# A change to a kernel

A Trainium2 kernel in raw Bass. Each change is traced through the code before it is run; then its result is given, and at the end why.

## The inputs

From the reference program:

~~~python
D_MODEL = 1024
BATCH = 1
SEQ = 512
DEPTH = 1
CHUNK = 64
RET_HEADS = 4
RET_QK_DIM = 256
RET_V_DIM = 256
RET_QK = RET_HEADS * RET_QK_DIM
RET_V = RET_HEADS * RET_V_DIM
POOL_WINDOWS = (2, 4, 8, 16)
POOL_GROUPS = 4
POOL_GROUP_DIM = 256
POOL_WIDTH = POOL_GROUPS * POOL_GROUP_DIM
N_BRANCH = 2
IN_WIDTH = 2 * RET_QK + 2 * RET_V + POOL_WIDTH + N_BRANCH * D_MODEL
D_FF = 2816
ROPE_BASE = 10000.0
NORM_EPS = 1e-6
FFN_RES_WEIGHT = 0.5
D_MIX = D_MODEL
D_CONV = D_MIX // 2
CONV_GROUPS = 8
CONV_GROUP_DIM = D_CONV // CONV_GROUPS
CONV_WIDTH = 3
GDN_HEADS = 4
GDN_HEAD_DIM = (D_MIX - D_CONV) // GDN_HEADS
GDN_WIDTH = GDN_HEADS * GDN_HEAD_DIM
GDN_CONV_WIDTH = 4
GDN_CHUNK = 64
D_IN_PROJ = 3 * D_CONV + 4 * GDN_WIDTH + 2 * GDN_HEADS
_drawn_inputs = setup_inputs
def setup_inputs(seed=0):
    out = dict(first_inputs(seed))
    for name, value in second_inputs(seed + 1).items():
        if name != "x":
            out[name + "_2"] = value
    return out
def setup_inputs(seed=0):
    import zlib
    import numpy as np
    out = dict(_drawn_inputs(seed))
    spreads = {}
    factors = {'norm_ffn1': 3.792,
     'norm_mix': 2.679,
     'gate_bias': 8.0,
     'pool_scale': 4.948,
     'norm_ffn2': 5.662,
     'gdn_dt_bias_2': 64.0,
     'gdn_out_norm_2': 3.844,
     'ffn2_norm_2': 3.477,
     'gdn_A_log_2': 8.0}
    for name, (base, spread) in spreads.items():
        noise = np.random.default_rng([zlib.crc32(name.encode()), seed]).standard_normal(out[name].shape)
        drawn = base * np.exp(spread * noise) if base else spread * noise
        out[name] = __import__('jax').numpy.asarray(drawn.astype(out[name].dtype))
    for name, factor in factors.items():
        out[name] = (out[name] * factor).astype(out[name].dtype)
    return out
~~~

## The kernel

This version passes the check below. Parts that the changes do not touch are left out, as marked.

~~~python
from contextlib import ExitStack
import numpy as np
import concourse.bass as bass
from concourse import mybir
F32 = mybir.dt.float32
F32R = mybir.dt.float32r
ALU = mybir.AluOpType
ACT = mybir.ActivationFunctionType
P = 128
S = 512
D = 1024
KD = D // P
# ... lines 13 to 15 left out
NT = S // P
HEADS = 4
# ... lines 18 to 21 left out
SLOTS = 4
LIMIT = 211968
LEAD = 2
# ... lines 25 to 38 left out
MIX2 = 28
def _plan():
    plan = {}
# ... lines 42 to 61 stand in the diff
                put(at, "first", 2 * pair, k)
            if k > 1:
                put(at, "second", 2 * pair + 1, k - 1)
# ... lines 65 to 72 stand in the diff
    for i in range(4):
        put(4 * (15 + 3 * i) + 1, "conv_square", i)
# ... lines 75 to 84 stand in the diff
NV = 0
for _name, _n2 in [("norm_ffn1", 8), ("norm_mix", 8), ("gate_bias", 16), ("pool_scale", 8), ("norm_ffn2", 8),
                   ("norm_final", 8), ("ffn1_norm_2", 8), ("mix_norm_2", 8), ("conv_short_w_2", 12),
                   ("conv_out_norm_2", 4), ("gdn_conv_w_2", 48), ("gdn_out_norm_2", 1), ("ffn2_norm_2", 8),
                   ("final_norm_2", 8), ("A_log", 4), ("dt_bias", 4), ("w_ab", 64)]:
    VEC[_name] = NV
    NV += _n2
C_ONES, C_IDENT, C_EPS, C_ONE, C_EDGE = 0, 128, 256, 257, 258
# ... lines 93 to 96 left out
LEVELS = 7
NC2 = C_LEVEL + (LEVELS + 1) * P
def build(nc, weights, x_t, vectors, const0, const1, const2, out):
    with ExitStack() as ctx:
        top = [0]
        def sbuf_at(name, offset, shape, dt=F32):
            with ExitStack() as c:
                if offset:
                    c.enter_context(nc.sbuf_tensor(name + "_below", [P, offset // 4], F32))
                t = c.enter_context(nc.sbuf_tensor(name, [P] + list(shape), dt))
            size = 4 * int(np.prod(shape))
            top[0] = max(top[0], offset + size)
            return t, offset + (size + 31) // 32 * 32
        def sem(name):
            return ctx.enter_context(nc.semaphore(name))
        at = 0
        h, at = sbuf_at("h", at, [KD, S])
        x_hi, at = sbuf_at("x_hi", at, [KD, S], F32R)
        x_lo, at = sbuf_at("x_lo", at, [KD, S], F32R)
# ... lines 116 to 166 left out
        q_t, a = sbuf_at("q_t", a, [HEADS, S])
# ... lines 168 to 172 left out
        y_inv_t, a = sbuf_at("y_inv_t", a, [NT, HEADS, P])
        gdn_hi, _ = sbuf_at("gdn_hi", a, [HEADS, S], F32R)
        k_t, a = sbuf_at("k_t", a, [HEADS, S])
        gdn_lo, _ = sbuf_at("gdn_lo", a, [HEADS, S], F32R)
# ... lines 177 to 184 stand in the diff
        c_gate, a = sbuf_at("c_gate", a, [2, S])
        c_y, a = sbuf_at("c_y", a, [2, S])
        v_t = c_y
        state, a = sbuf_at("state", a, [HEADS, W2])
        batch_root, a = sbuf_at("batch_root", a, [48])
# ... lines 190 to 198 left out
        x_inv = [x_and_l[:, 1], x_and_l[:, 3], x_and_l2[:, 1], x_and_l2[:, 3]]
        level_m = [tile_of(tail_a, 1), lane1[:, 0]]
        level_p = [tile_of(tail_b, 1), lane1[:, 1]]
# ... lines 202 to 206 left out
        sums = ctx.enter_context(nc.psum_tensor("sums", [P, S], F32))
        mixb = [ctx.enter_context(nc.psum_tensor(f"mixb{i}", [P, S], F32)) for i in range(3)]
        ones, ident = cst[:, C_ONES:C_ONES + P], cst[:, C_IDENT:C_IDENT + P]
        eps, one = cst[:, C_EPS:C_EPS + 1], cst[:, C_ONE:C_ONE + 1]
        def vcol(name, j, n=1):
            return vec[:, VEC[name] + j:VEC[name] + j + n]
        SMALL = ["g", "beta", "z", "nz", "u", "w", "lnw", "eq", "d", "cum", "total", "e_cum", "e_left", "e_total",
                 "neg_a", "ab4"]
        def sm(name):
            i = 16 * SMALL.index(name)
            return small[:, i:i + 16]
        def per_head(name, c):
            i = 16 * SMALL.index(name) + 4 * c
            return small[:, i:i + 4].unsqueeze(2).to_broadcast([P, HEADS, P])
# ... lines 221 to 223 left out
        def bank_h(bank):
            return bank[:, :].rearrange("p (h n) -> p h n", h=HEADS)
# ... lines 226 to 276 left out
        merged_hi_done = sem("merged_hi_done")
        merged_done = sem("merged_done")
# ... lines 279 to 286 stand in the diff
        conv_done = sem("conv_done")
        conv_sig = sem("conv_sig")
        conv_act = sem("conv_act")
# ... lines 290 to 298 left out
        batch_summed = sem("batch_summed")
        batch_rooted = sem("batch_rooted")
# ... lines 301 to 304 left out
        k_copied = sem("k_copied")
# ... lines 306 to 309 left out
        p_copied = [sem(f"p_copied{i}") for i in range(2)]
        xp_done = [sem(f"xp_done{i}") for i in range(2)]
        yp_done = [sem(f"yp_done{i}") for i in range(2)]
        x_step = [sem(f"x_step{i}") for i in range(2)]
        y_step = [sem(f"y_step{i}") for i in range(2)]
# ... lines 315 to 320 left out
        l_done = sem("l_done")
        lt_turned = sem("lt_turned")
# ... lines 323 to 328 stand in the diff
        vn_copied = sem("vn_copied")
        os_done = sem("os_done")
# ... lines 331 to 335 left out
        def counter(engine, semaphore):
            count = [0]
            def step(instruction):
                count[0] += 1
                instruction.then_inc(semaphore, 1)
                engine.wait_ge(semaphore, count[0])
# ... lines 342 to 352 left out
        def _(sp):
# ... lines 354 to 360 left out
            with sp.Fori(1, NB // SLOTS) as turn:
                for slot in range(SLOTS):
                    sp.wait_ge(block_done, SLOTS * turn + (slot - SLOTS + 1))
                    sp.dma_start(w_raw[:, slot, :], weights[SLOTS * turn + slot]).then_inc(loaded[slot], 16)
# ... lines 365 to 369 left out
        def _(pe):
# ... lines 371 to 474 left out
            def take(bank, semaphore, value):
                if bank in emptied:
                    pe.wait_ge(*emptied[bank])
                emptied[bank] = (semaphore, value)
                return mixb[bank]
# ... lines 480 to 486 left out
            def batch_spread_out(i, bank):
                pe.wait_ge(batch_inverted, i // 4 + 1)
                for t in range(NT):
                    for part in (batch_hi, batch_lo):
                        r = part[:, 4 * i + t:4 * i + t + 1].to_broadcast([P, P])
                        last = pe.matmul(bank[:, t * P:(t + 1) * P], r, ident_r[:, :], start=part is batch_hi,
                                         stop=part is batch_lo)
                last.then_inc(batch_spread, 1)
            def l2_sum(i):
                if i == 0:
                    pe.wait_ge(inv_used, SUM["norm4"] + 1)
# ... lines 498 to 503 stand in the diff
                pe.wait_ge(k2_loaded, 16)
                pe.matmul(bank[:, 0:16], k2c[:, C_TRI:C_TRI + P], sm("g"), start=True, stop=True)
                pe.matmul(bank[:, 16:32], ones, sm("g"), start=True, stop=True).then_inc(ab_done, 1)
            def turn_k(hd):
                bank = take(1, k_copied, hd + 1)
# ... lines 509 to 512 left out
            def turn_v(hd):
                bank = take(2, v_copied, hd + 1)
                pe.wait_ge(conv_act, 2 * HEADS + hd + 1)
# ... lines 516 to 518 left out
            def rows(c):
# ... lines 520 to 524 left out
            def products(c):
# ... lines 526 to 533 left out
            def turn_l(c):
                l_bank, a_bank = take(0, lt_copied, c + 1), take(1, lt_copied, c + 1)
                pe.wait_ge(l_done, c + 1)
                pe.wait_ge(ld_done, 2 * c + 2)
                for hd in range(HEADS):
                    o = slice(hd * P, (hd + 1) * P)
                    pe.transpose(l_bank[:, o], x_inv[c][:, hd, :], ident)
                    last = pe.transpose(a_bank[:, o], decay_a[c][:, hd, :], ident)
# ... lines 542 to 548 stand in the diff
                else:
                    pe.wait_ge(x_step[lane], (LEVELS - 2) * (c // 2) + k - 1)
                for hd in range(HEADS):
                    last = pe.matmul(bank[:, hd * P:(hd + 1) * P], level_m[lane][:, hd, :], x_inv[c][:, hd, :],
                                     start=True, stop=True)
                last.then_inc(p_done[lane], 1)
            def second(c, k):
                lane, i = c % 2, (LEVELS - 1) * (c // 2) + k
                pe.wait_ge(p_copied[lane], i)
# ... lines 558 to 569 stand in the diff
                last.then_inc(yp_done[lane], 1)
            def read_state(c):
                t = slice(c * P, (c + 1) * P)
                bank = take(0, r_done, c + 1)
                pe.wait_ge(state_done, c + 1)
                pe.wait_ge(y_step[0], (LEVELS - 1) * (c // 2 + 1))
                pe.wait_ge(y_step[1], (LEVELS - 1) * (c // 2 + 1))
# ... lines 577 to 580 left out
            def new_values(c):
                bank = take(1, vn_copied, c + 1)
                pe.wait_ge(r_done, c + 1)
                for hd in range(HEADS):
                    last = pe.matmul(bank[:, hd * P:(hd + 1) * P], y_inv_t[:, c, hd, :], v_tk[:, c, hd, :],
                                     start=True, stop=True)
                last.then_inc(vn_done, 1)
            def outputs(c):
# ... lines 589 to 595 stand in the diff
                    pe.matmul(o_bank[:, o], v_tk[:, c, hd, :], at_t[:, c, hd, :], start=False, stop=True)
                for hd in range(HEADS):
                    last = pe.matmul(s_bank[:, hd * P:(hd + 1) * P], k_tk[:, c, hd, :], v_tk[:, c, hd, :],
# ... lines 599 to 604 left out
            def out_sum(hd):
                if hd == 0:
                    pe.wait_ge(inv_used, SUM["conv3"] + 1)
                batch_sum(2 * HEADS + hd)
# ... lines 609 to 615 stand in the diff
            pe.wait_ge(tables_loaded, 16)
            pe.wait_ge(cst_loaded, 16)
            ffn(0)
# ... lines 619 to 702 left out
            for j in range(MIX2):
                take_block(n + j)
                take_bank(a + j)
                for k in range(KD):
# ... lines 707 to 710 left out
                    if k % 2:
                        for stage, args in PLAN.get(4 * j + k // 2, ()):
                            if stage in stages:
# ... lines 714 to 732 stand in the diff
                                                                              for p in range(2)]:
                if part == 0:
# ... lines 735 to 748 left out
        def _(act):
            def split(n):
                if n < NB:
                    slot = n % SLOTS
                    act.wait_ge(loaded[slot], 16 * (n // SLOTS + 1))
                    act.activation(w_hi[:, slot, :], w_raw[:, slot, :], ACT.Copy).then_inc(hi_split, 1)
            def split_in_loop(b, turn):
                slot = b % SLOTS
                act.wait_ge(loaded[slot], 16 * turn + 16 * (b // SLOTS + 1))
                act.activation(w_hi[:, slot, :], w_raw[:, slot, :], ACT.Copy).then_inc(hi_split, 1)
            def residual(r, m):
# ... lines 760 to 770 left out
                if gain:
                    act.activation(x_hi[:, m, :], h[:, m, :], ACT.Copy, scale=vcol(gain, m)).then_inc(x_hi_done, 1)
# ... lines 773 to 855 left out
            def pooled_split(j):
                act.wait_ge(pool_out_done, j + 1)
                act.activation(pooled_hi[:, j, :], p_out[:, j % 2, :], ACT.Copy).then_inc(pooled_hi_done, 1)
# ... lines 859 to 865 left out
            for g in range(4):
                split(n + g + LEAD)
                act.wait_ge(block_done, n + g + 1)
                for m in range(2):
                    j = 2 * g + m
                    act.activation(mix_hi[:, j, :], acc[(a + j) % 4][:, :], ACT.Copy,
                                   scale=vcol("pool_scale", j)).then_inc(mix_hi_done, 1)
# ... lines 873 to 898 left out
                split(n + m + LEAD)
                residual(2, m)
# ... lines 901 to 908 stand in the diff
            step = counter(act, act_step)
            def batch_square(i, src):
                if i >= 2:
                    act.wait_ge(batch_summed, i - 1)
                act.activation(square[:, i % 2, :], src, ACT.Square).then_inc(batch_sq, 1)
            def batch_root_of(i):
                act.wait_ge(batch_summed, 4 * i + 4)
# ... lines 916 to 923 stand in the diff
                act.activation(sm("e_total"), mixb[0][:, 16:32], ACT.Exp).then_inc(ab_act, 1)
                act.wait_ge(ab_ready, 2)
                act.activation(sm("e_left"), sm("e_left"), ACT.Exp).then_inc(ab_act, 1)
            def over_tiles(bank):
                return bank[:, :].rearrange("p (c n) -> p c n", c=NT)
            def turn_k(hd):
                act.wait_ge(k_turned, hd + 1)
                act.activation(k_tk[:, :, hd, :], over_tiles(mixb[1]), ACT.Copy).then_inc(k_copied, 1)
            def turn_v(hd):
                act.wait_ge(v_turned, hd + 1)
                act.activation(v_tk[:, :, hd, :], over_tiles(mixb[2]), ACT.Copy).then_inc(v_copied, 1)
            def rows(c):
# ... lines 936 to 942 stand in the diff
                act.activation(l_t[c], bank_h(mixb[0]), ACT.Copy)
                act.activation(at_t[:, c, :, :], bank_h(mixb[1]), ACT.Copy).then_inc(lt_copied, 1)
# ... lines 945 to 951 stand in the diff
            def outputs(c):
                act.wait_ge(os_done, c + 1)
                act.activation(o_t[:, :, c * P:(c + 1) * P], bank_h(mixb[2]), ACT.Copy).then_inc(o_copied, 1)
# ... lines 955 to 959 left out
            def conv_norm(i):
                act.wait_ge(inv_used, SUM[f"conv{i}"] + 1)
                if i == 3:
                    act.wait_ge(y_step[0], 2 * (LEVELS - 1))
                act.activation(final_hi[:, i, :], c_y[:, i % 2, :], ACT.Copy).then_inc(c_hi, 1)
            def out_sum(hd):
                if hd == 0:
                    act.wait_ge(o_copied, NT)
                batch_square(2 * HEADS + hd, o_t[:, hd, :])
# ... lines 969 to 975 stand in the diff
            for j in range(MIX2):
                if j >= 2:
                    split(n + j + LEAD)
                for s in range(3):
# ... lines 980 to 995 stand in the diff
                    act.activation(sm("neg_a")[:, 0:4], vcol("A_log", 0, 4), ACT.Exp)
                    step(act.activation(sm("u"), sm("nz"), ACT.Exp))
                    act.activation(sm("w"), sm("u"), ACT.Copy, bias=1.0)
                    act.activation(sm("lnw"), sm("u"), ACT.Ln, bias=one).then_inc(ab_act, 1)
                for stage, args in PLAN.get(4 * j + 3, ()):
                    if stage in stages:
# ... lines 1002 to 1008 stand in the diff
                residual(5, m)
            ffn(3)
            take_root("norm6", 1.0 / D)
        @block.vector
        def _(dve):
            step = counter(dve, dve_step)
            def split(n):
                if n < NB:
                    slot = n % SLOTS
                    dve.wait_ge(hi_split, n + 1)
                    dve.tensor_tensor(w_lo[:, slot, :], w_raw[:, slot, :], w_hi[:, slot, :].bitcast(F32),
                                      ALU.subtract).then_inc(lo_split, 1)
            def residual(r, m):
                gain, phase, scale = NORM[r]
                if phase:
# ... lines 1024 to 1028 left out
                    dve.scalar_tensor_tensor(h[:, m, :], acc[a % 4][:, :], scale, h[:, m, :], ALU.mult,
                                             ALU.add).then_inc(drained, 1)
# ... lines 1031 to 1034 left out
                if gain:
                    dve.wait_ge(x_hi_done, KD * [0, 1, 2, 3, 4, 5][r] + m + 1)
                    dve.scalar_tensor_tensor(x_lo[:, m, :], h[:, m, :], vcol(gain, m), x_hi[:, m, :].bitcast(F32),
                                             ALU.mult, ALU.subtract).then_inc(x_done, 1)
            def split_inverse(name, r, width=4):
                step(dve.tensor_copy(inv_hi[:, 0:width], r))
                dve.tensor_tensor(inv_lo[:, 0:width], r, inv_hi[:, 0:width].bitcast(F32),
                                  ALU.subtract).then_inc(inverted, 1)
# ... lines 1043 to 1053 left out
            def ffn(f):
# ... lines 1055 to 1080 left out
                with dve.Fori(1, 2 * KF // SLOTS) as i:
                    for u in range(2):
                        for b in (2 * u, 2 * u + 1):
                            slot = (b + LEAD) % SLOTS
# ... lines 1085 to 1190 left out
            for hd in range(HEADS):
                b, o = n + 6 * hd, a + 6 * hd
                def rotate(pair):
# ... lines 1194 to 1196 left out
                    dve.wait_ge(block_done, b + 2 * pair + 2)
# ... lines 1198 to 1232 left out
                split(n + m + LEAD)
                residual(2, m)
# ... lines 1235 to 1258 stand in the diff
                step(dve.tensor_scalar(sm("eq"), sm("d"), 0.0, None, ALU.is_equal))
                dve.tensor_tensor(sm("d"), sm("d"), sm("eq"), ALU.add)
                step(dve.tensor_tensor(sm("lnw"), sm("lnw"), sm("eq"), ALU.add))
                step(dve.reciprocal(sm("d"), sm("d")))
# ... lines 1263 to 1269 left out
            def batch_root_of(i):
                o = slice(16 * i, 16 * i + 16)
                dve.wait_ge(batch_rooted, i + 1)
                step(dve.reciprocal(batch_inv[:, o], batch_root[:, o]))
                step(dve.tensor_copy(batch_hi[:, o], batch_inv[:, o]))
                dve.tensor_tensor(batch_lo[:, o], batch_inv[:, o], batch_hi[:, o].bitcast(F32),
                                  ALU.subtract).then_inc(batch_inverted, 1)
            def l2_norm(i):
# ... lines 1278 to 1282 left out
            def decays():
                dve.wait_ge(k2_loaded, 16)
                dve.wait_ge(ab_act, 2)
                dve.tensor_tensor(sm("e_left"), sm("total"), sm("cum"), ALU.subtract).then_inc(ab_ready, 1)
            def rows(c):
# ... lines 1288 to 1291 left out
            def products(c):
                dve.wait_ge(decay_ready, c + 1)
                dve.wait_ge(kk_done, c + 1)
                dve.tensor_tensor(x_inv[c], bank_h(mixb[0]), decay_e[c], ALU.mult).then_inc(ld_done, 1)
                dve.tensor_tensor(decay_a[c], bank_h(mixb[1]), decay_e[c], ALU.mult).then_inc(ld_done, 1)
            def turn_l(c):
                dve.wait_ge(lt_turned, c + 1)
                dve.wait_ge(ld_done, 2 * c + 2)
                step(dve.tensor_tensor(decay_e[c], x_inv[c], over_heads(C_LEVEL), ALU.mult))
                step(dve.tensor_tensor(x_inv[c], ident_h, decay_e[c], ALU.subtract))
                dve.wait_ge(lt_copied, c + 1)
                step(dve.tensor_tensor(decay_e[c], l_t[c], over_heads(C_LEVEL + P), ALU.mult))
                dve.tensor_tensor(y_inv_t[:, c, :, :], ident_h, decay_e[c], ALU.subtract).then_inc(x0_done, 1)
            def second(c, k):
                lane, i = c % 2, (LEVELS - 1) * (c // 2) + k
                if k == 1:
                    dve.wait_ge(x0_done, c + 1)
                else:
# ... lines 1310 to 1322 stand in the diff
            def outputs(c):
                dve.wait_ge(os_done, c + 1)
                step(dve.tensor_tensor(state[:, :, :], state[:, :, :], per_head("e_total", c), ALU.mult))
                dve.tensor_tensor(state[:, :, :], state[:, :, :], bank_h(mixb[0]), ALU.add).then_inc(state_done, 1)
            def conv_sum(i):
                invert(f"conv{i}", width=8)
            def conv_norm(i):
# ... lines 1330 to 1333 left out
                dve.tensor_tensor(final_lo[:, i, :], c_y[:, i % 2, :], final_hi[:, i, :].bitcast(F32),
                                  ALU.subtract).then_inc(c_split, 1)
            def out_lo(hd):
                dve.wait_ge(o_hi, hd + 1)
                dve.tensor_tensor(gdn_lo[:, hd, :], o_t[:, hd, :], gdn_hi[:, hd, :].bitcast(F32),
                                  ALU.subtract).then_inc(o_split, 1)
            def out_norm(hd):
                i = 2 * HEADS + hd
                dve.wait_ge(batch_spread, i + 1)
                bank = sums if hd == HEADS - 1 else mixb[hd]
                dve.scalar_tensor_tensor(o_t[:, hd, :], o_t[:, hd, :], vcol("gdn_out_norm_2", 0), bank[:, :], ALU.mult,
# ... lines 1345 to 1351 stand in the diff
            for j in range(MIX2):
                if j >= 2:
# ... lines 1354 to 1360 left out
                if j < 12:
                    if j >= 2:
                        dve.wait_ge(conv_act, j - 1)
# ... lines 1364 to 1378 left out
                elif j < 24:
                    i, u = (j - 12) // 3, (j - 12) // 3 % 2
                    if j == 12:
                        dve.wait_ge(conv_act, 12)
                    if j % 3 == 0:
                        dve.tensor_tensor(c_gate[:, u, :], bank, rstd[:, :], ALU.mult).then_inc(drained, 1)
# ... lines 1385 to 1399 left out
                    else:
                        dve.tensor_tensor(c_gate[:, u, :], bank, rstd[:, :], ALU.mult).then_inc(drained, 1)
# ... lines 1402 to 1409 left out
                for stage, args in PLAN.get(4 * j + 3, ()):
                    if stage in stages:
# ... lines 1412 to 1418 stand in the diff
                    split(n + m + LEAD)
                residual(5, m)
# ... lines 1421 to 1427 left out
        def _(pool):
            step = counter(pool, pool_step)
            def add_square(r, m):
# ... lines 1431 to 1436 left out
                else:
                    pool.wait_ge(sq_summed, i)
                    pool.tensor_tensor(sumsq[:, :], sumsq[:, :], square[:, m % 2, :], ALU.add).then_inc(sq_summed, 1)
                if r == 3:
# ... lines 1441 to 1443 left out
                    else:
                        pool.wait_ge(sq2_summed, m)
                        pool.tensor_tensor(sumsq2[:, :], sumsq2[:, :], square2[:, m % 2, :],
                                           ALU.add).then_inc(sq2_summed, 1)
            def ffn(f):
                out0 = OUT0[f"ffn{f}_in"]
                with pool.Fori(0, KF // 2) as i:
                    for u in range(2):
# ... lines 1452 to 1457 left out
                        pool.tensor_tensor(hid_lo[:, 2 * i + u, :], f_hid[:, u, :], hid_hi[:, 2 * i + u, :].bitcast(F32),
                                           ALU.subtract).then_inc(hid_done, 1)
# ... lines 1460 to 1473 left out
            for j in range(8):
# ... lines 1475 to 1486 left out
                pool.tensor_tensor(p_out[:, u, :], p_out[:, u, :], p_raw[:, u, PADP:],
                                   ALU.subtract).then_inc(pool_out_done, 1)
# ... lines 1489 to 1496 left out
            for hd in range(HEADS):
                o = a + 6 * hd
                for pair in range(2):
                    pool.wait_ge(drained, o + 2 * pair + 1)
                    pool.tensor_tensor(qk[:, 2 * pair, :], rot[:, 0, :], rot[:, 1, :], ALU.subtract).then_inc(rotated, 1)
                    pool.wait_ge(drained, o + 2 * pair + 2)
                    pool.tensor_tensor(qk[:, 2 * pair + 1, :], rot[:, 2, :], rot[:, 3, :], ALU.add).then_inc(rotated, 1)
# ... lines 1504 to 1516 left out
            def rows(c):
# ... lines 1518 to 1520 left out
            def products(c):
                pool.wait_ge(ld_done, 2 * c + 1)
                pool.tensor_tensor(x_inv[c], x_inv[c], per_head("beta", c), ALU.mult).then_inc(l_done, 1)
                t = slice(c * P, (c + 1) * P)
                pool.wait_ge(exp_done, 2 * c + 2)
# ... lines 1526 to 1535 stand in the diff
                if i > 1:
# ... lines 1537 to 1547 stand in the diff
                        if stage in stages:
                            stages[stage](*args)
                if j < 12:
# ... lines 1551 to 1554 left out
                    pool.tensor_tensor(dst, c_acc[:, j % 2, :], c_sig[:, j % 2, :], ALU.mult).then_inc(conv_act, 1)
                elif j < 24:
                    i, u = (j - 12) // 3, (j - 12) // 3 % 2
                    pool.wait_ge(drained, OUT0["gdn_qkv"] + j + 1)
                    if j % 3 == 1:
                        pool.tensor_tensor(c_raw[:, u, 4:], c_sig[:, u, :], c_gate[:, u, :], ALU.mult).then_inc(c_gated, 1)
                    elif j % 3 == 2:
# ... lines 1562 to 1566 left out
                        pool.tensor_tensor(c_y[:, u, :], c_acc[:, u, :], c_gate[:, u, :], ALU.mult).then_inc(c_prod, 1)
                else:
                    hd = j - 24
                    pool.wait_ge(z_sig, hd + 1)
                    if hd == 0:
                        for lane in range(2):
                            pool.wait_ge(y_step[lane], 2 * (LEVELS - 1))
                    pool.tensor_tensor(z_t[:, hd, :], c_acc[:, j % 2, :], c_sig[:, j % 2, :],
                                       ALU.mult).then_inc(z_ready, 1)
# ... lines 1576 to 1582 stand in the diff
def _blocks(w, order=None):
    k, m = w.shape
# ... lines 1585 to 1621 left out
def _vectors(v):
# ... lines 1623 to 1632 left out
    ab = v["w_mix_in_2"][0][:, 28 * P:]
# ... lines 1634 to 1646 left out
    for hd in range(HEADS):
# ... lines 1648 to 1673 left out
~~~

## The check

Each version is built for the chip and then run in the instruction-level simulator with its race detector on. The run must end, and the outputs must be finite and agree with the reference within bounds. A version can fail by a data race, a semaphore race, a deadlock, NaN or inf, wrong values, a read of memory that it has not written, or a refusal by the build. The simulator fills memory that was never written with NaN and refuses most reads of bytes that still belong to an earlier tile.

## Change 1, to the kernel above

~~~diff
--- before.py
+++ after.py
@@ -42,20 +42,22 @@
     def put(slot, stage, *args):
         plan.setdefault(slot, []).append((stage, args))
     for i in range(8):
-        put(4 * (i + 2) + 2, "l2_sum", i)
-    for i in range(2):
-        put(4 * (4 * i + 5) + 3, "batch_root", i)
-    for i, slot in enumerate([25, 29, 33, 37, 42, 44, 45, 47]):
+        put(4 * (i + 3) + 1, "l2_sum", i)
+    put(26, "batch_root", 0)
+    put(42, "batch_root", 1)
+    for i, slot in enumerate([29, 32, 35, 38, 44, 45, 46, 47]):
         put(slot, "l2_norm", i)
-    put(27, "decays")
-    for i, slot in enumerate([31, 39, 46, 49]):
-        put(slot, "turn_k", i)
-        put(4 * (10 + i) + (3 if i < 3 else 2), "turn_v", i)
-    for c, (rows, products, turned) in enumerate([(41, 48, 50), (43, 49, 51), (58, 62, 66), (67, 71, 75)]):
+    put(28, "decays")
+    for i in range(HEADS):
+        put([34, 40, 49, 51][i], "turn_k", i)
+        put([43, 48, 53, 55][i], "turn_v", i)
+    for c, (rows, products, turned) in enumerate([(37, 49, 52), (41, 50, 53), (58, 62, 66), (67, 70, 73)]):
         put(rows, "rows", c)
         put(products, "products", c)
         put(turned, "turn_l", c)
-    for pair, start in enumerate([54, 76]):
+    for i in range(5):
+        put([4, 5, 6, 7, 10][i], "ab", i)
+    for pair, start in enumerate([56, 75]):
         for k in range(1, 8):
             at = start + 3 * (k - 1)
             if k < 7:
@@ -65,8 +67,8 @@
             if k < 7:
                 put(at + 1, "first", 2 * pair + 1, k)
                 put(at + 2, "second", 2 * pair, k)
-    for c, slot in enumerate([77, 83, 95, 100]):
-        gap = 2 if c < 2 else 1
+    for c, slot in enumerate([75, 81, 95, 100]):
+        gap = 1 if c == 2 else 2
         put(slot, "read_state", c)
         put(slot + gap, "new_values", c)
         put(slot + 2 * gap + (c == 2), "outputs", c)
@@ -75,10 +77,10 @@
         put(4 * (15 + 3 * i) + 3, "conv_sum", i)
         put(4 * (16 + 3 * i) + 2, "conv_norm", i)
     for i in range(HEADS):
-        put(104 + i // 2, "out_sum", i)
-    put(106, "batch_root", 2)
-    for i in range(HEADS - 1):
-        put(109 + i, "out_norm", i)
+        put(106 + i // 2, "out_sum", i)
+    put(108, "batch_root", 2)
+    for i in range(2):
+        put(110 + i, "out_norm", i)
     return plan
 PLAN = _plan()
 VEC = {}
@@ -177,8 +179,7 @@
         k_tk, a = sbuf_at("k_tk", a, [NT, HEADS, W2])
         at_t, a = sbuf_at("at_t", a, [NT, HEADS, P])
         small, a = sbuf_at("small", a, [16 * 16])
-        wab_hi, a = sbuf_at("wab_hi", a, [KD, 8], F32R)
-        wab_lo, a = sbuf_at("wab_lo", a, [KD, 8], F32R)
+        w_ab, a = sbuf_at("w_ab", a, [KD, 8])
         c_raw, a = sbuf_at("c_raw", a, [2, 4 + S])
         c_acc, a = sbuf_at("c_acc", a, [2, S])
         c_sig, a = sbuf_at("c_sig", a, [2, S])
@@ -279,8 +280,8 @@
         y_ready = sem("y_ready")
         stored = sem("stored")
         ab_done = sem("ab_done")
-        wab_split = sem("wab_split")
-        wab_hi_done = sem("wab_hi_done")
+        wab_done = sem("wab_done")
+        ab_copied = sem("ab_copied")
         ab_ready = sem("ab_ready")
         ab_act = sem("ab_act")
         g_cum = sem("g_cum")
@@ -323,6 +324,7 @@
         lt_copied = sem("lt_copied")
         x0_done = sem("x0_done")
         q_dec = sem("q_dec")
+        k_dec = sem("k_dec")
         ks_done = sem("ks_done")
         r_done = sem("r_done")
         vn_done = sem("vn_done")
@@ -498,6 +500,21 @@
                 batch_sum(i)
             def l2_norm(i):
                 batch_spread_out(i, take(i % 3, batch_used, i + 1))
+            def ab(part):
+                if part == 0:
+                    take(0, ab_copied, 1)
+                    pe.wait_ge(wab_done, 1)
+                if part < 4:
+                    for k in (2 * part, 2 * part + 1):
+                        last = pe.matmul(mixb[0][0:8, :], w_ab[:, k, :], h[:, k, :], start=k == 0, stop=k == KD - 1)
+                    if part == 3:
+                        last.then_inc(ab_done, 1)
+                else:
+                    bank = take(1, ab_ready, 1)
+                    pe.wait_ge(ab_copied, 1)
+                    for t in range(NT):
+                        last = pe.transpose(bank[:, 8 * t:8 * t + 8], c_gate[0:8, 0, t * P:(t + 1) * P], ident[0:8, 0:8])
+                    last.then_inc(ab_done, 1)
             def decays():
                 bank = take(0, ab_act, 2)
                 pe.wait_ge(g_cum, 1)
@@ -542,7 +559,7 @@
                 last.then_inc(lt_turned, 1)
             def first(c, k):
                 lane, i = c % 2, (LEVELS - 1) * (c // 2) + k
-                bank = take(lane, p_copied[lane], i)
+                bank = take(2, p_copied[lane], i)
                 pe.wait_ge(m_ready[lane], i)
                 if k == 1:
                     pe.wait_ge(x0_done, c + 1)
@@ -558,12 +575,12 @@
                 if k > 1:
                     pe.wait_ge(y_step[lane], i - 1)
                 if k < LEVELS - 1:
-                    x_bank = take(2, x_step[lane], (LEVELS - 2) * (c // 2) + k)
+                    x_bank = take(0, x_step[lane], (LEVELS - 2) * (c // 2) + k)
                     for hd in range(HEADS):
                         last = pe.matmul(x_bank[:, hd * P:(hd + 1) * P], y_inv_t[:, c, hd, :], level_p[lane][:, hd, :],
                                          start=True, stop=True)
                     last.then_inc(xp_done[lane], 1)
-                y_bank = take(lane, y_step[lane], i)
+                y_bank = take(1, y_step[lane], i)
                 for hd in range(HEADS):
                     last = pe.matmul(y_bank[:, hd * P:(hd + 1) * P], level_p[lane][:, hd, :], y_inv_t[:, c, hd, :],
                                      start=True, stop=True)
@@ -589,7 +606,8 @@
                 t = slice(c * P, (c + 1) * P)
                 o_bank, s_bank = take(2, o_copied, c + 1), take(0, state_done, c + 2)
                 pe.wait_ge(vn_copied, c + 1)
-                pe.wait_ge(q_dec, 2 * c + 2)
+                pe.wait_ge(q_dec, c + 1)
+                pe.wait_ge(k_dec, c + 1)
                 for hd in range(HEADS):
                     o = slice(hd * P, (hd + 1) * P)
                     pe.matmul(o_bank[:, o], state[:, hd, :], q_t[:, hd, t], start=True, stop=False)
@@ -609,7 +627,7 @@
             def out_norm(hd):
                 i = 2 * HEADS + hd
                 batch_spread_out(i, sums if hd == HEADS - 1 else take(hd, batch_used, i + 1))
-            stages = dict(l2_sum=l2_sum, l2_norm=l2_norm, decays=decays, turn_k=turn_k, turn_v=turn_v, rows=rows,
+            stages = dict(ab=ab, l2_sum=l2_sum, l2_norm=l2_norm, decays=decays, turn_k=turn_k, turn_v=turn_v, rows=rows,
                           products=products, turn_l=turn_l, first=first, second=second, read_state=read_state,
                           new_values=new_values, outputs=outputs, conv_sum=conv_sum, conv_norm=conv_norm,
                           out_sum=out_sum, out_norm=out_norm)
@@ -714,19 +732,10 @@
                                 stages[stage](*args)
                 if j == 0:
                     token_sums("norm4", [sumsq[:, :]], sq_summed, 5 * KD)
-                    pe.wait_ge(wab_split, 1)
-                    bank = take(0, ab_ready, 1)
-                    for t in range(NT):
-                        x = slice(t * P, (t + 1) * P)
-                        o = bank[:, 8 * t:8 * t + 8]
-                        for k in range(KD):
-                            pe.matmul(o, x_hi[:, k, x], wab_hi[:, k, :], start=k == 0, stop=False)
-                            pe.matmul(o, x_lo[:, k, x], wab_hi[:, k, :], start=False, stop=False)
-                            last = pe.matmul(o, x_hi[:, k, x], wab_lo[:, k, :], start=False, stop=k == KD - 1)
-                    last.then_inc(ab_done, 1)
                 if j == 1:
                     spread_inverse("norm4")
-            out_norm(HEADS - 1)
+            for hd in range(2, HEADS):
+                out_norm(hd)
             n, a = FIRST["mix2_out"], OUT0["mix2_out"]
             pe.wait_ge(c_split, 4)
             for part, m in [(0, 0), (0, 1), (0, 2), (1, 0), (1, 1), (1, 2)] + [(p, m) for m in range(3, KD)
@@ -901,8 +910,6 @@
             ffn(1)
             ffn(2)
             n, a = FIRST["gdn_qkv"], OUT0["gdn_qkv"]
-            act.activation(wab_hi[:, :, :], vcol("w_ab", 0, 64).rearrange("p (k n) -> p k n", k=KD),
-                           ACT.Copy).then_inc(wab_hi_done, 1)
             split(n + LEAD)
             take_root("norm4", 1.0 / D)
             split(n + 1 + LEAD)
@@ -916,8 +923,12 @@
                 o = slice(16 * i, 16 * i + 16)
                 act.activation(batch_root[:, o], sums[:, o], ACT.Sqrt, scale=1.0 if i < 2 else 1.0 / W2,
                                bias=eps).then_inc(batch_rooted, 1)
+            def ab(part):
+                if part == 3:
+                    act.wait_ge(ab_done, 1)
+                    act.activation(c_gate[0:8, 0, :], mixb[0][0:8, :], ACT.Copy).then_inc(ab_copied, 1)
             def decays():
-                act.wait_ge(ab_done, 2)
+                act.wait_ge(ab_done, 3)
                 act.activation(sm("cum"), mixb[0][:, 0:16], ACT.Copy)
                 act.activation(sm("total"), mixb[0][:, 16:32], ACT.Copy)
                 act.activation(sm("e_cum"), mixb[0][:, 0:16], ACT.Exp)
@@ -936,7 +947,7 @@
                 act.wait_ge(diff_done, c + 1)
                 act.activation(decay_e[c], decay_e[c], ACT.Exp).then_inc(exp_done, 1)
                 if c >= 2:
-                    act.wait_ge(q_dec, 2 if c == 2 else 6)
+                    act.wait_ge(q_dec, 1 if c == 2 else 3)
                 act.activation(row_exp[c], bank_h(mixb[0]), ACT.Exp).then_inc(exp_done, 1)
             def turn_l(c):
                 act.wait_ge(lt_turned, c + 1)
@@ -945,7 +956,7 @@
             def first_product(c, k):
                 lane = c % 2
                 act.wait_ge(p_done[lane], (LEVELS - 1) * (c // 2) + k)
-                act.activation(level_p[lane], bank_h(mixb[lane]), ACT.Copy).then_inc(p_copied[lane], 1)
+                act.activation(level_p[lane], bank_h(mixb[2]), ACT.Copy).then_inc(p_copied[lane], 1)
             def new_values(c):
                 act.wait_ge(vn_done, c + 1)
                 act.activation(v_tk[:, c, :, :], bank_h(mixb[1]), ACT.Copy).then_inc(vn_copied, 1)
@@ -969,7 +980,7 @@
             def out_norm(hd):
                 act.wait_ge(o_gated, hd + 1)
                 act.activation(gdn_hi[:, hd, :], o_t[:, hd, :], ACT.Copy).then_inc(o_hi, 1)
-            stages = dict(batch_root=batch_root_of, decays=decays, turn_k=turn_k, turn_v=turn_v, rows=rows,
+            stages = dict(ab=ab, batch_root=batch_root_of, decays=decays, turn_k=turn_k, turn_v=turn_v, rows=rows,
                           turn_l=turn_l, first=first_product, new_values=new_values, outputs=outputs,
                           conv_square=conv_square, conv_sum=conv_sum, conv_norm=conv_norm, out_sum=out_sum,
                           out_norm=out_norm)
@@ -980,16 +991,16 @@
                     for stage, args in PLAN.get(4 * j + s, ()):
                         if stage in stages:
                             stages[stage](*args)
+                if 1 <= j <= 8:
+                    i = j - 1
+                    act.wait_ge(conv_act, j)
+                    batch_square(i, (q_t, k_t)[i % 2][:, i // 2, :])
                 if j < 12:
                     act.wait_ge(conv_done, j + 1)
                     act.activation(c_sig[:, j % 2, :], c_acc[:, j % 2, :], ACT.Sigmoid).then_inc(conv_sig, 1)
                 elif j >= 24:
                     act.wait_ge(drained, a + j + 1)
                     act.activation(c_sig[:, j % 2, :], c_acc[:, j % 2, :], ACT.Sigmoid).then_inc(z_sig, 1)
-                if 1 <= j <= 8:
-                    i = j - 1
-                    act.wait_ge(conv_act, j)
-                    batch_square(i, (q_t, k_t)[i % 2][:, i // 2, :])
                 if j == 3:
                     act.wait_ge(ab_ready, 1)
                     act.activation(sm("beta"), sm("beta"), ACT.Sigmoid)
@@ -1002,7 +1013,8 @@
                         stages[stage](*args)
             n, a = FIRST["mix2_out"], OUT0["mix2_out"]
             split(n + LEAD)
-            out_norm(HEADS - 1)
+            for hd in range(2, HEADS):
+                out_norm(hd)
             for m in range(KD):
                 if m:
                     split(n + m + LEAD)
@@ -1235,24 +1247,27 @@
             ffn(1)
             ffn(2)
             n, a = FIRST["gdn_qkv"], OUT0["gdn_qkv"]
-            dve.wait_ge(wab_hi_done, 1)
-            dve.tensor_tensor(wab_lo[:, :, :], vcol("w_ab", 0, 64).rearrange("p (k n) -> p k n", k=KD),
-                              wab_hi[:, :, :].bitcast(F32), ALU.subtract).then_inc(wab_split, 1)
+            dve.tensor_tensor(w_ab[:, :, :], vcol("w_ab", 0, 64).rearrange("p (k n) -> p k n", k=KD),
+                              vcol("mix_norm_2", 0, KD).unsqueeze(2).to_broadcast([P, KD, 8]),
+                              ALU.mult).then_inc(wab_done, 1)
             split(n + LEAD)
             invert("norm4", rtok[:, 0:4])
             split(n + 1 + LEAD)
             keep_inverse("norm4", rstd[:, :])
             dve.wait_ge(zeroed, 2)
-            dve.wait_ge(ab_done, 1)
-            ab = mixb[0][:, 0:32].rearrange("p (c n) -> p c n", c=NT)
             token = rtok[:, 0:4].unsqueeze(2).to_broadcast([P, NT, HEADS])
             def ch(name):
                 return sm(name).rearrange("p (c n) -> p c n", c=NT)
-            dve.tensor_tensor(ch("beta"), ab[:, :, 0:4], token, ALU.mult)
-            step(dve.tensor_tensor(ch("z"), ab[:, :, 4:8], token, ALU.mult))
-            step(dve.tensor_tensor(ch("z"), ch("z"),
-                                   vcol("dt_bias", 0, 4).unsqueeze(1).to_broadcast([P, NT, HEADS]), ALU.add))
-            dve.scalar_tensor_tensor(sm("nz"), sm("z"), -1.0, sm("z"), ALU.mult, ALU.min).then_inc(ab_ready, 1)
+            def ab(part):
+                if part == 4:
+                    dve.wait_ge(ab_done, 2)
+                    inputs = mixb[1][:, 0:32].rearrange("p (c n) -> p c n", c=NT)
+                    dve.tensor_tensor(ch("beta"), inputs[:, :, 0:4], token, ALU.mult)
+                    step(dve.tensor_tensor(ch("z"), inputs[:, :, 4:8], token, ALU.mult))
+                    step(dve.tensor_tensor(ch("z"), ch("z"),
+                                           vcol("dt_bias", 0, 4).unsqueeze(1).to_broadcast([P, NT, HEADS]), ALU.add))
+                    dve.scalar_tensor_tensor(sm("nz"), sm("z"), -1.0, sm("z"), ALU.mult,
+                                             ALU.min).then_inc(ab_ready, 1)
             def log_decay():
                 dve.wait_ge(ab_act, 1)
                 step(dve.tensor_scalar(sm("d"), sm("w"), -1.0, None, ALU.add))
@@ -1310,13 +1325,13 @@
                     dve.wait_ge(y_step[lane], i - 1)
                 if k < LEVELS - 1:
                     dve.wait_ge(xp_done[lane], (LEVELS - 2) * (c // 2) + k)
-                    dve.tensor_tensor(x_inv[c], x_inv[c], bank_h(mixb[2]), ALU.subtract).then_inc(x_step[lane], 1)
+                    dve.tensor_tensor(x_inv[c], x_inv[c], bank_h(mixb[0]), ALU.subtract).then_inc(x_step[lane], 1)
                 dve.wait_ge(yp_done[lane], i)
-                dve.tensor_tensor(y_inv_t[:, c, :, :], y_inv_t[:, c, :, :], bank_h(mixb[lane]),
+                dve.tensor_tensor(y_inv_t[:, c, :, :], y_inv_t[:, c, :, :], bank_h(mixb[1]),
                                   ALU.subtract).then_inc(y_step[lane], 1)
             def read_state(c):
                 dve.wait_ge(ks_done, c + 1)
-                dve.wait_ge(q_dec, 2 * NT)
+                dve.wait_ge(q_dec, NT)
                 step(dve.tensor_tensor(carry, bank_h(mixb[0]), per_head("e_cum", c), ALU.mult))
                 step(dve.tensor_tensor(v_tk[:, c, :, :], v_tk[:, c, :, :], carry, ALU.subtract))
                 dve.tensor_tensor(v_tk[:, c, :, :], v_tk[:, c, :, :], per_head("beta", c), ALU.mult).then_inc(r_done, 1)
@@ -1345,7 +1360,7 @@
                                          ALU.mult).then_inc(batch_used, 1)
                 if hd:
                     out_lo(hd - 1)
-            stages = dict(batch_root=batch_root_of, l2_norm=l2_norm, decays=decays, rows=rows, products=products,
+            stages = dict(ab=ab, batch_root=batch_root_of, l2_norm=l2_norm, decays=decays, rows=rows, products=products,
                           turn_l=turn_l, second=second, read_state=read_state, outputs=outputs, conv_sum=conv_sum,
                           conv_norm=conv_norm, out_norm=out_norm)
             dve.memset(state[:, :, :], 0.0).then_inc(state_done, 1)
@@ -1412,7 +1427,8 @@
                         stages[stage](*args)
             n, a = FIRST["mix2_out"], OUT0["mix2_out"]
             split(n + LEAD)
-            out_norm(HEADS - 1)
+            for hd in range(2, HEADS):
+                out_norm(hd)
             out_lo(HEADS - 1)
             for m in range(KD):
                 if m:
@@ -1526,10 +1542,6 @@
                 pool.wait_ge(ld_done, 2 * c + 2)
                 pool.tensor_tensor(q_t[:, :, t], q_t[:, :, t], row_exp[c],
                                    ALU.mult).then_inc(q_dec, 1)
-            def turn_l(c):
-                pool.wait_ge(ab_act, 3)
-                pool.wait_ge(k_copied, HEADS)
-                pool.tensor_tensor(k_tk[:, c, :, :], k_tk[:, c, :, :], per_head("e_left", c), ALU.mult).then_inc(q_dec, 1)
             def first(c, k):
                 lane, i = c % 2, (LEVELS - 1) * (c // 2) + k
                 pool.wait_ge(lt_copied, c + 1)
@@ -1537,11 +1549,16 @@
                     pool.wait_ge(p_done[lane], i - 1)
                 pool.tensor_tensor(level_m[lane], l_t[c], over_heads(C_LEVEL + (k + 1) * P),
                                    ALU.mult).then_inc(m_ready[lane], 1)
+                if k == 3:
+                    pool.wait_ge(ab_act, 3)
+                    pool.wait_ge(k_copied, HEADS)
+                    pool.tensor_tensor(k_tk[:, c, :, :], k_tk[:, c, :, :], per_head("e_left", c),
+                                       ALU.mult).then_inc(k_dec, 1)
             def out_norm(hd):
                 pool.wait_ge(batch_used, 2 * HEADS + hd + 1)
                 pool.wait_ge(z_ready, hd + 1)
                 pool.tensor_tensor(o_t[:, hd, :], o_t[:, hd, :], z_t[:, hd, :], ALU.mult).then_inc(o_gated, 1)
-            stages = dict(rows=rows, products=products, turn_l=turn_l, first=first, out_norm=out_norm)
+            stages = dict(rows=rows, products=products, first=first, out_norm=out_norm)
             for j in range(MIX2):
                 for s in range(3):
                     for stage, args in PLAN.get(4 * j + s, ()):
@@ -1576,7 +1593,8 @@
                 for stage, args in PLAN.get(4 * j + 3, ()):
                     if stage in stages:
                         stages[stage](*args)
-            out_norm(HEADS - 1)
+            for hd in range(2, HEADS):
+                out_norm(hd)
             for m in range(KD):
                 add_square(5, m)
             ffn(3)
~~~

### Trace

1. Hunks in order.
   - The plan moves l2_sum, batch_root, l2_norm, decays, turn_k, turn_v, rows, products and turn_l. It adds "ab" at slots 4, 5, 6, 7, 10 and starts the pairs at 56 and 75. read_state, new_values, outputs and the output norm move too.
   - `w_ab` [KD, 8] F32 replaces `wab_hi`/`wab_lo`.
   - Semaphores `wab_done`, `ab_copied`, `k_dec` are new, and `wab_split`, `wab_hi_done` go.
   - PE gains `ab` on mixb[0], mixb[1]. `first` uses mixb[2], and `second` uses mixb[0] (x) and mixb[1] (y). `outputs` waits on both `q_dec` and `k_dec`. Two output norms now follow the loop.
   - ACT gains `ab(3)`, waits `ab_done` 3 in decays, waits `q_dec` 1 or 3 in rows, and squares before its sigmoid.
   - DVE builds `w_ab`, and its beta/z work moves to `ab(4)`.
   - Pool loses turn_l, and its k_tk scaling moves to `first` at k == 3.

2. Arithmetic of `ab`. The removed code multiplied x_hi + x_lo, i.e. h times the norm gain, by the weights. The new one folds `vcol("mix_norm_2", 0, KD)` into `w_ab` and multiplies by plain `h`. The token factor is still applied in `ab(4)`. Shapes: lhsT [128, 8], rhs [128, 512], out [8, 512] fp32, exactly one bank. The transposes take [8, 128] with `ident[0:8, 0:8]` to [128, 8], four of them at columns 0 to 31. Head columns 0:4 and 4:8 keep their meaning. All operands are F32 and legal.

3. Who writes `w_ab` and `h`? DVE issues `w_ab` after ffn(2) and increments `wab_done`, and part 0 waits for 1. The residual that writes h precedes x_lo and x_done on DVE, and the j = 0 main matmuls consume x_lo, so h is complete by slot 4. The eight matmuls are one accumulation group, start only at k = 0. Main matmuls interleave in the acc banks, so no other start clears mixb[0].

4. `c_gate` as scratch: ACT writes partitions 0 to 7 after `ab_done` 1. PE transposes after `ab_copied` 1, then DVE waits `ab_done` 2. The later writer of c_gate is DVE at j = 12, on the queue that already held that wait.

5. Could the start deadlock? PE j = 1 needs only `wab_done` and reaches spread_inverse at its end. DVE then leaves keep_inverse and does j = 0 and 1. ACT j = 1 waits `conv_act` 1, which Pool supplies from ACT's j = 0 sigmoid, then `conv_done` 2, then runs ab(3). PE slot 10 (j = 2) gets `ab_copied`. DVE ab(4) gets 2 and increments `ab_ready`. ACT's j = 3 `wait_ge(ab_ready, 1)` is met. Decays makes `ab_done` 3 on PE, matching ACT's 3. Only PE increments `ab_done`.

6. Squares: ACT at j handles i = j - 1 and waits `batch_summed` j - 2, supplied by l2_sum(j - 3) at slot 4j + 1. At j = 7 that is slot 29 for l2_sum(4), which needs the square of ACT j = 5. PE meets decays at 28 first. Its producers were already due by slot 27 in the old plan, so PE does not depend on ACT's j = 7 sigmoid. At j = 3, l2_sum(0) at 13 needs the square of j = 1. No cycle. batch_root 0 at 26 follows l2_sum(3) at 25, and batch_root 1 at 42 follows l2_sum(7) at 41. Whether `batch_sum(4)` waits for the root's read of `sums` is in unprinted lines, and the old order had l2_sum(4) after root 0 as well.

7. l2_norm at 29, 32, 35, 38, 44 to 47 takes banks 0, 1, 2, 0, 1, 2, 0, 1. Key heads are normalized at 32, 38, 45, 47, before turn_k at 34, 40, 49, 51. Bank handovers go through `emptied` in PE order, so each take of a bank already in `emptied` waits for the previous reader.

8. turn_v(1) is now at 48, in j = 12, while Pool j = 11 rewrites the second half of v_t, and its wait is unprinted. If Pool stalls until turn_v(1), PE must reach slot 48 without Pool j = 11. turn_v(1) needs `conv_act` 10 (Pool j = 9), and bank 2 needs l2_norm(5), done by DVE in j = 11 before its main part. ACT's copy is at slot 48. DVE waits `conv_act` 12 only in the main part of j = 12, after products at 49 and 50, which need `decay_ready` 2 from Pool's slot 41 at the latest. It progresses.

9. c_y aliases v_t: does Pool's j = 14 write beat turn_v(2) at 53? Pool waits for the drain of j = 14. DVE does that drain after second(0, 1) at 58, which waited `xp_done` from PE, issued after 55. Ordered.

10. Inversion banks by hand. 56 first(0,1) takes bank 2. 57 first(1,1) takes bank 2 after `p_copied[0]` 1. 58 second(0,1) takes banks 0 and 1. 59 first(0,2) takes bank 2 after `p_copied[1]` 1, then second(1,1) waits `x_step[0]` 1 and `y_step[0]` 1. ACT and DVE read the same renamed banks. Overwriting level_p[0] for k = 2 waits `p_done`, which follows second(0,1) on PE; the TensorE page says matmuls complete in program order. Middle, slot 62: products(2) takes 0 and 1 after second(0,2) at 61, then first(0,3), second(1,2), the same order on DVE. Last: second(1,6) at 74 takes bank 1 only.

11. Second pair: first(2,1) and read_state(0) share slot 75. `y_step` 6 on both lanes came by 74. second(2,1) at 77 takes bank 0 after `r_done` 1, and new_values(0) follows on bank 1. outputs(0) at 79 waits bank 2's `p_copied[1]` 8, which ACT supplies earlier in its same slot. Pair 2 ends at 93, read_state(2) is at 95 (`y_step` 12), outputs(2) at 98 feeds read_state(3) at 100, and outputs(3) is at 104.

12. Split semaphore: `q_dec` counts products 0 to 3, up to NT. `k_dec` counts first(c,3) at 62, 63, 81, 82; outputs at 79, 85, 98, 104 ask c + 1. The scaling keeps its `ab_act` 3 and `k_copied` waits.

13. ACT rows(2) once waited for products(0) and (1), now `q_dec` 1. If row_exp[2] shared bytes with row_exp[1], would that race? ACT's slot 57 waits `p_done[1]` 1, PE there waited `m_ready[1]` 1, and Pool issues that after the products(1) update on its own queue. That covers either alias, as far as Pool's order goes. rows(3) waits 3, covering 0 to 2. The alias list itself is unprinted, as are the buffers behind the earlier rows(0) at 37.

14. Tail: out_sum at 106 and 107, root at 108, out_norm 0 and 1 at 110 and 111, 2 and 3 after the loop on PE, ACT, DVE and Pool alike. DVE's slot 111 `out_lo(0)` needs ACT's out_norm(0) at 110, which needs Pool at 110 and `z_ready` 1 from j = 24. DVE increments `batch_used` before out_lo. ACT's slot 111 precedes its split and needs only Pool's slot 111. No cycle.

15. Weighing: nothing printed breaks. The riskiest new access is ACT's write into c_gate and PE's read of it, closed by `pe.wait_ge(ab_copied, 1)` and DVE's `wait_ge(ab_done, 2)`. Remaining doubt lies in unprinted aliases behind the earlier rows. The forecast is a pass.

Verdict before the run: it passes the check (chance of passing: 80 in 100).

### Result

The version failed with a data race.

~~~text
PsumBankConflict: PSUM bank conflict (core 0): Activation READ(sums) and the earlier PE WRITE(sums) both use PSUM bank 4, partitions 0-31, and nothing orders them: the earlier instruction is PE instruction #7134 and engine Activation is only synchronized with PE instructions through #7104.
Prior Instruction I-4501 :  PE Matmult out=[dt.float32@sums_set+19:[[512, 128], [1, 1]]] in=[dt.float32@cst_set:[[322, 128], [1, 1]], dt.float32@square_set+384:[[1024, 128], [1, 128]]] start_tensor_calc=True stop_tensor_calc=True tile_size=(128, 128) tile_position=(0, 0)  update:S[batch_summed]++1
Current Instruction I-7744 : ACT Activation wait:S[batch_summed]>=4 out=[dt.float32@batch_root_set:[[48, 128], [1, 16]]] in=[dt.float32@sums_set:[[512, 128], [1, 16]], dt.float32@cst_set+256:[[322, 128], [1, 1]], 1, 0] func=ActivationFunctionType.Sqrt  update:S[batch_rooted]++1
~~~

## Trying a fix

ACT's `batch_root(0)` at slot 26 reads `sums` after `batch_summed` 4. PE #7104 fits `l2_sum(3)` at slot 25; #7134 fits `l2_sum(4)` at slot 29: likely 24 main matmuls, two in `decays`, four token sums. Its square slot is 0, as for any even index. Nothing makes that write wait for the root's read. Formerly `l2_norm(0)` at slot 25 waited for `batch_inverted` 1, which DVE raises after `batch_rooted` 1, and `l2_sum(4)` came at 26. The change puts both at 29, where the plan lists `l2_sum` first; `[29, 32, 35, 38, 44, 45, 46, 47]` sets it off. The repair can order the read before that write. A PE wait on `batch_rooted` keeps the new plan. Root 1 is covered by `l2_norm(4)` at 44, root 2 by the output norms.

~~~diff
--- before.py
+++ after.py
@@ -498,4 +498,6 @@
                 if i == 0:
                     pe.wait_ge(inv_used, SUM["norm4"] + 1)
+                if i == 4:
+                    pe.wait_ge(batch_rooted, 1)
                 batch_sum(i)
             def l2_norm(i):
~~~

`batch_rooted` reaches 1 only when the ACT read of `sums` completes, so `l2_sum(4)` can no longer meet it. ACT issues that root at slot 26, needing `l2_sum(3)` at 25, before the squares of j = 6 and j = 7; PE waits only at 29, so no cycle appears. No other count changes. The remaining risk is a second fault hidden behind this one, chiefly an unprinted alias behind the earlier `rows(0)` or the moved norms. Chance of passing: 77 in 100.

The patched version passed the check.

The run confirms that `pe.wait_ge(batch_rooted, 1)` at `i == 4` orders the root's read of `sums` before the next sum, and that it hid no second fault that the check finds; the patched version was not run on a chip. The patch cures the fault and keeps the whole plan, giving up only the overlap of that root with `l2_sum(4)`. The 24 main matmuls were a guess at left-out lines, marked "likely".

## Why change 1 failed

The rule is in the message and in the Trainium skill's PSUM page: a TensorE write and a ScalarE read of one bank and quadrant collide even at different columns. Here the columns do differ: the root reads 0 to 15, the sum writes 16 to 19.

On a chip. An overlap would raise `PSUM_COLLISION` and can spoil the read; not run.

The trace in hindsight. Step 6 failed. It raised the right question, whether `batch_sum(4)` waits for the root's read, then left it to unprinted lines and added "the old order had l2_sum(4) after root 0 as well". Slot numbers order stages within one engine; the root runs on ACT and the sum on PE. Step 7 listed the new 29 for the norm without comparing it with the sum's 29.

The printed code pointed to it. Between `l2_sum(3)` at 25 and `l2_sum(4)` at 29 the only stage that PE meets is `decays` at 28, whose printed waits, `ab_copied` 1 through `take`, `g_cum` and `k2_loaded`, include neither `batch_rooted` nor `batch_inverted`. The square that `l2_sum(4)` consumes is issued in ACT's j = 5, before the root at slot 26, so it gives no order either. The bodies of `batch_sum`, `take_block` and `take_bank` are not printed; the message, by which nothing orders the two accesses, shows that no wait in them does.

Step 15's "nothing printed breaks" falls with this, and so does its placing of the remaining doubt in aliases behind the earlier rows, since step 6 had left this question open. The patched version passed, so those aliases hid no fault that the check finds.

To carry over. When a schedule edit moves a stage that rewrites a PSUM bank, or a stage whose wait orders that rewrite, find the wait that ordered it after the other engine's read of that bank and quadrant, disjoint columns included. Check that this wait, or another that gives the same order, is still issued before the rewrite, also within one slot.
